# A change to a kernel

A Trainium2 kernel in raw Bass. Each change is traced through the code before it is run; then its result is given, and at the end why.

## The inputs

From the reference program:

~~~python
D_MODEL = 1024
BATCH = 1
SEQ = 512
DEPTH = 1
SSM_WIDTH = D_MODEL // 2
SSM_GROUP = 16
SSM_GROUPS = SSM_WIDTH // SSM_GROUP
SSM_STATE = 64
DT_MIN = 1e-3
DT_MAX = 1e-1
MLA_HEADS = 8
MLA_NOPE = 64
MLA_ROPE = 32
MLA_V = 64
MLA_Q_LORA = 384
MLA_KV_LORA = 256
ROPE_THETA = 10000.0
Q_BLOCK = 128
N_BRANCHES = 2
IN_SPLITS = [SSM_WIDTH,
             SSM_WIDTH + MLA_Q_LORA,
             SSM_WIDTH + MLA_Q_LORA + MLA_KV_LORA,
             SSM_WIDTH + MLA_Q_LORA + MLA_KV_LORA + MLA_ROPE]
IN_WIDTH = SSM_WIDTH + MLA_Q_LORA + MLA_KV_LORA + MLA_ROPE + N_BRANCHES * D_MODEL
MEM_TOKENS = 256
MEM_HEADS = 4
MEM_HEAD_DIM = D_MODEL // MEM_HEADS
PEER_HEADS = 8
PEER_N_KEYS = 128
PEER_EXPERTS = PEER_N_KEYS * PEER_N_KEYS
PEER_KEY_DIM = 256
PEER_HALF = PEER_KEY_DIM // 2
PEER_TOPK = 16
PEER_TOKEN_BLOCK = 128
NORM_EPS = 1e-6
kernel_name = "hybrid_s5_mla_peer_encoder"
~~~

The reference program's inputs, by name, type and shape:

~~~text
x: float32 [1, 512, 1024]
mem: float32 [1, 256, 1024]
positions: int32 [1, 512]
g_mix: float32 [1, 1024]
w_in: float32 [1, 1024, 3232]
b_gate: float32 [1, 2048]
ssm_lam_re: float32 [1, 2, 32, 64]
ssm_lam_im: float32 [1, 2, 32, 64]
ssm_log_dt: float32 [1, 2, 32]
ssm_b_re: float32 [1, 2, 32, 64, 16]
ssm_b_im: float32 [1, 2, 32, 64, 16]
ssm_c_re: float32 [1, 2, 32, 16, 64]
ssm_c_im: float32 [1, 2, 32, 16, 64]
ssm_d: float32 [1, 512]
w_ssm_glu: float32 [1, 512, 2048]
g_q_lora: float32 [1, 384]
w_uq: float32 [1, 384, 768]
g_kv_lora: float32 [1, 256]
w_ukv: float32 [1, 256, 1024]
w_mla_o: float32 [1, 512, 1024]
w_out: float32 [1, 1024, 1024]
g_mem_q: float32 [1, 1024]
g_mem_kv: float32 [1, 1024]
w_mem_q: float32 [1, 1024, 1024]
w_mem_kv: float32 [1, 1024, 2048]
w_mem_o: float32 [1, 1024, 1024]
g_peer: float32 [1, 1024]
w_peer_q: float32 [1, 1024, 2048]
peer_sub_keys: float32 [1, 8, 2, 128, 128]
peer_u: float32 [1, 16384, 1024]
peer_v: float32 [1, 16384, 1024]
g_final: float32 [1024]
~~~

## The kernel

This version passes the check below. Parts that the changes do not touch are left out, as marked.

~~~python
import math
from contextlib import ExitStack
import numpy as np
import concourse.bass as bass
import concourse.mybir as mybir
F32 = mybir.dt.float32
F32R = mybir.dt.float32r
I32 = mybir.dt.int32
U32 = mybir.dt.uint32
ALU = mybir.AluOpType
ACT = mybir.ActivationFunctionType
AX = mybir.AxisListType
P = 128
T, D = 512, 1024
NT, KD = T // P, D // P
EPS = 1e-6
SW, G, CG = 512, 32, 16
CH = P // CG
M = T // CH
LAGS = 2 * CH - 1
GB = 8
NB = G // GB
# ... lines 23 to 59 left out
    c[:, C_ROPE + 3] = 1.0
    c[96:112, C_ROPE + 3] = -1.0
    return c
LATENT_JOBS = [(("cq", 0), 0, 0), (("cq", 1), 0, 128), (("cq", 2), 1, 0),
               (("ckv", 0), 1, 128), (("ckv", 1), 2, 0), (("kr",), 2, 128)]
def psum_jobs():
    j = [("par",), ("vec",)]
    j += [("xT", k) for k in range(KD)] + [("C", 0), ("C", 1)]
    j += [("u", q) for q in range(4)]
# ... lines 69 to 83 stand in the diff
        h, qt = divmod(i, NT)
        if i < NH * NT:
            j.append(("S", i))
        if 2 <= i < NH * NT + 2:
            j.append(("PT", i - 2))
        if qt == 2 and h + 1 < NH:
            j += [("Q", h + 1)] + [("K", h + 1)] * (h % 2)
        if i >= 3 and (i - 3) % NT == NT - 1:
# ... lines 92 to 145 left out
def encoder_layer(nc, x, mem, positions, g_mix, w_in, b_gate, ssm_lam_re, ssm_lam_im, ssm_log_dt,
# ... lines 147 to 150 left out
    with ctx:
# ... lines 152 to 158 left out
        ones = sb("ones", P, P)
# ... lines 160 to 162 left out
        H = sb("H", P, NT, D)
# ... lines 164 to 167 left out
        XN, XNr = shared("XN", NT * D, "XNr")
# ... lines 169 to 172 left out
        R, Rr = shared("R", 28416, "Rr")
        xn = XN[:, :].rearrange("p (t d) -> p t d", t=NT)
        def reg(lo, *shape, base=R, parts=P):
            n = int(np.prod(shape))
            v = base[0:parts, lo:lo + n]
            names = "abcd"[:len(shape)]
            if len(shape) > 1:
                v = v.rearrange(f"p ({' '.join(names)}) -> p {' '.join(names)}",
                                **dict(zip(names, shape)))
            return v
        Hf = H[:, :, :].rearrange("p t d -> p (t d)")
        U = reg(0, G, M)
        cqT, ckvT = reg(2048, 3, T), reg(3584, 2, T)
        VB = [reg(4608, GB, CH, CG), reg(5632, GB, CH, CG)]
        bb = [reg(6656, G, CG), reg(7168, G, CG)]
        Cc = [reg(7680, G, CG), reg(8192, G, CG)]
        EXT = [reg(8704, GB, LAGS, CG), reg(10624, GB, LAGS, CG)]
        Wtmp = reg(27456, NB, CH, CG)
        BT = [reg(12544, GB, P), reg(13568, GB, P)]
# ... lines 192 to 199 stand in the diff
        Craw = [reg(18688, NB, P), reg(19200, NB, P)]
        sm = reg(23296, 96, G)
        krT = reg(26368, T)
        mask = reg(26880, M)
        negC = reg(26944, G, CG)
        parrow = [reg(27456 + 128 * i, P, parts=G) for i in range(4)]
        drow = reg(27968, P, parts=G)
        dtrow = reg(28096, 2, parts=G)
        Wst = [[m[:, at + 1024 * r:at + 1024 * (r + 1)].rearrange("p (g j c) -> p g j c", g=GB, j=CH)
                for r in range(2)] for m, at in ((Hf, 0), (Hf, 2048), (WS, 0), (WS, 2048))]
        ustage = XN[:, 0:2048].rearrange("p (g q c) -> p g q c", g=G, q=4)
        lags = XN[0:CG, 0:GB * LAGS * CG].rearrange("p (g l c) -> p g l c", g=GB, l=LAGS)
        ytok = XN[0:M, :].rearrange("p (j n) -> p j n", j=CH)
        Tre = XN[:, 2048:4096].rearrange("p (g m) -> p g m", g=G)
# ... lines 214 to 225 left out
        lat = [reg(21504, T), reg(22016, T)]
        latsq = Hf[:, 0:5 * T].rearrange("p (k t) -> p k t", k=5)
        mixtmp = [[reg(16384 + 512 * (5 * q + i), T) for i in range(5)] for q in range(2)]
        mixTs = [reg(12288, KD, T, base=Rr), reg(4608, KD, T, base=Rr)]
        memx = reg(0, 2, D)
        memTs = [reg(26368, KD, MT, base=Rr), reg(22528, KD, MT, base=Rr)]
        KmT, Vm = reg(2048, KD, MT), reg(9728, 2, D)
# ... lines 233 to 244 left out
        Vb = [reg(at, D) for at in (10240, 11264, 12288, 13312, 14336, 3072, 7168, 4096, 5120, 6144, 8192, 9216)]
        diag = [reg((19456 if i < 8 else 1024) + P * i, P) for i in range(DRING)]
        gprow = reg(23040, D)
        gfrow = reg(24064, D)
        prod = reg(25088, D)
# ... lines 250 to 267 left out
        junk = reg(17408, D)
        junk1, junk2 = reg(24064, D), reg(19456, D)
        ps = [ctx.enter_context(nc.psum_tensor(f"bank{i}", [P, 512], F32)) for i in range(6)]
        xq = ctx.enter_context(nc.psum_tensor("bank67", [P, D], F32))
# ... lines 272 to 282 left out
        c_dve, c_act, c_pool, c_loop = [sem(n) for n in ("c_dve", "c_act", "c_pool", "c_loop")]
        sq_done, var_done, std_done, xn_done = [sem(n) for n in ("sq_done", "var_done", "std_done", "xn_done")]
        ones_set, zeros_set, par_rows = [sem(n) for n in ("ones_set", "zeros_set", "par_rows")]
        args_done, trig_done, table_done = [sem(n) for n in ("args_done", "trig_done", "table_done")]
        vb_done, ext_done, w_done, s_done, yg_done, pow_done = [
            sem(n) for n in ("vb_done", "ext_done", "w_done", "s_done", "yg_done", "pow_done")]
        decay_set, scanned = sem("decay_set"), sem("scanned")
        lat_sq, lat_var, lat_std, lat_done = [sem(n) for n in ("lat_sq", "lat_var", "lat_std", "lat_done")]
# ... lines 291 to 294 left out
        w_hi, w_lo = sem("w_hi"), sem("w_lo")
        mnegmax, mp_done = sem("mnegmax"), sem("mp_done")
        qw_in, q_filled, q_copied, s_filled, s_copied = [
            sem(n) for n in ("qw_in", "q_filled", "q_copied", "s_filled", "s_copied")]
        idx_ready, gates_neg, gates_exp = [sem(n) for n in ("idx_ready", "gates_neg", "gates_exp")]
        dots, gelu_done, w_ready, diag_done, v_summed = [
            sem(n) for n in ("dots", "gelu_done", "w_ready", "diag_done", "v_summed")]
        acc_taken, final_done = sem("acc_taken"), sem("final_done")
# ... lines 303 to 311 stand in the diff
        def take(pe, key):
            b, n = place[key]
            if n:
                pe.wait_ge(drained[b], n)
            return ps[b]
        def full(key):
            return filled[place[key][0]]
        def await_full(eng, key):
            b, n = place[key]
            eng.wait_ge(filled[b], n + 1)
            return ps[b]
        def empty(key):
            return drained[place[key][0]]
        def await_drained(eng, key):
            b, n = place[key]
            eng.wait_ge(drained[b], n + 1)
        plan = slab_plan()
        slab_no = {k: i for i, (k, _) in enumerate(plan)}
# ... lines 330 to 333 left out
        def slab_parts(key):
# ... lines 335 to 356 left out
            if kind == "mix":
                lo = P * key[1]
                s = slab(key, 4, 3 * P)
                return [(s[:, :, 0:P], rows(w_ssm_glu, lo, lo + P)),
                        (s[:, :, P:2 * P], rows(w_ssm_glu, D + lo, D + lo + P)),
                        (s[:, :, 2 * P:3 * P], rows(w_mla_o, lo, lo + P))]
            if kind == "gates":
                lo = SW + QL + KVL + ROPE + 128 * key[1]
                s = slab(key, 8, 256)
                return [(s[:, :, 0:128], rows(w_in, lo, lo + 128)),
                        (s[:, :, 128:256], rows(w_in, lo + D, lo + D + 128))]
            w, lo = {"out": (w_out, 0), "mk": (w_mem_kv, 0), "mv": (w_mem_kv, D), "mq": (w_mem_q, 0),
# ... lines 369 to 372 left out
        for n, (key, _) in enumerate(plan):
# ... lines 374 to 379 left out
        unit_no = {k: i for i, (k, _, _) in enumerate(units)}
        def unit(key):
# ... lines 382 to 385 left out
            elif kind in ("gs", "gm"):
                src = slab(("gates", i), 8, 256)[:, :, P * (kind == "gm"):P * (kind == "gm") + P]
            elif kind == "mq":
# ... lines 389 to 403 left out
        def await_place(eng, no):
            key, _, whole = units[no]
# ... lines 406 to 409 left out
            elif whole != units[no - 1][2] or key == ("out", 1):
                await_full(eng, units[no - 1 - (key == ("out", 1))][1][-1])
            elif no >= 2:
                await_full(eng, units[no - 2][1][-1])
        qw = slab(("pq", 0), 8, 256)
        Ub = [WS[:, D * i:D * i + D] for i in range(4)] + [reg(15360 + D * i, D) for i in range(4)]
        for n in range(2):
            at = SLAB * (slab_no[("mo", n)] % SLOTS)
            Ub += [slabs[:, at + D * i:at + D * i + D] for i in range(2)]
# ... lines 419 to 421 left out
        def _(sp):
# ... lines 423 to 427 left out
            sp.dma_start(drow[:, 0:CG], ssm_d[0].rearrange("(g c) -> g c", g=G)).then_inc(d_par, 16)
# ... lines 429 to 449 left out
            for q in range(NB):
                await_drained(sp, ("D", q, NB - 1))
                if q:
                    await_full(sp, ("Y", q - 1))
# ... lines 454 to 459 left out
            await_full(sp, ("Y", NB - 1))
# ... lines 461 to 491 left out
        before = [sum(NORMS[:k]) for k in range(6)]
# ... lines 493 to 496 left out
        def _(act):
# ... lines 498 to 502 left out
            def copy_out(key, dst, src, scale=1.0):
                act.activation(dst, src, ACT.Copy, scale=scale).then_inc(empty(key), 1)
            def squares(part, src, scratch, kind=None):
                k, tiles = PARTS[part]
                for t in tiles:
# ... lines 508 to 512 left out
                    settle(act.activation(scratch, src[:, t, :], ACT.Square, accum_out=sumsq(k, t)))
                act.sem_inc(sq_done, 1)
                act.wait_ge(var_done, part + 1)
                lo, hi = 16 * k + tiles[0], 16 * k + tiles[-1] + 1
                act.activation(stat[:, 8 + lo:8 + hi], stat[:, 4 + lo:4 + hi], ACT.Sqrt).then_inc(std_done, 1)
# ... lines 518 to 533 left out
            for d in range(2):
                settle(act.activation(parrow[2][:, 64 * d:64 * d + 64],
                                      dtrow[:, d:d + 1].to_broadcast([G, 64]), ACT.Copy))
            act.activation(parrow[3].rearrange("g (j c) -> g j c", j=CH),
                           drow[:, 0:CG].unsqueeze(1).to_broadcast([G, CH, CG]), ACT.Copy).then_inc(par_rows, 1)
# ... lines 539 to 551 left out
            for q in range(4):
                b = await_full(act, ("u", q))
                copy_out(("u", q), ustage[:, :, q, :], b[:, :].rearrange("p (g c) -> p g c", g=G))
            for q in range(G // 4):
                b = await_full(act, ("uT", q))
                src = b[0:64, :].rearrange("p (g m j) -> p g j m", g=4, j=2)
                settle(act.activation(U[0:64, 4 * q:4 * q + 4, :], src[:, :, 0, :], ACT.Copy))
                copy_out(("uT", q), U[64:128, 4 * q:4 * q + 4, :], src[:, :, 1, :])
            def latent(key):
                dst = krT if key == ("kr",) else (cqT if key[0] == "cq" else ckvT)[:, key[1], :]
                b = await_full(act, key)
                copy_out(key, dst, b[:, :])
            def windows(q):
                act.wait_ge(w_done, q + 1)
                act.wait_ge(zeros_set, 1)
                if q:
                    await_full(act, ("D", q - 1, NB - 1))
                for r, c in enumerate((Cc[0], negC)):
                    w = Wst[q][r]
                    act.activation(EXT[r][:, :, CH - 1, :], c[:, GB * q:GB * q + GB, :], ACT.Copy).then_inc(ext_done, 1)
                    act.activation(EXT[r][0:64, :, CH:, :].rearrange("p g j c -> p g (j c)"),
# ... lines 573 to 585 stand in the diff
                    b = await_full(act, ("D", q, s))
                    copy_out(("D", q, s), lags[:, 2 * s:2 * s + 2, :, :].rearrange("p g l c -> p (g l c)"),
                             b[0:CG, 0:2 * LAGS * CG])
            def decays(q):
                if q:
                    act.wait_ge(scanned, q)
                for g in range(GB):
                    n = GB * q + g
                    ins = act.activation(M8[:, g, :], mask, ACT.Copy, scale=sm[:, 12, n:n + 1])
                ins.then_inc(decay_set, 1)
            def gelu(q):
# ... lines 597 to 624 stand in the diff
                b = await_full(act, ("yt", q))
                for g in range(4):
                    ins = act.activation(ytok[:, :, 64 * q + 16 * g:64 * q + 16 * g + 16],
                                         b[0:M, P * g:P * g + P].rearrange("p (j c) -> p j c", j=CH), ACT.Copy)
                ins.then_inc(empty(("yt", q)), 1)
            for f in range(4):
                b = await_full(act, ("yT", f))
                high(("yT", f), yTs[0][:, f, :].rearrange("p (m j) -> p j m", j=CH),
# ... lines 633 to 649 left out
            def exponentials(i, key, width, bufs, negs, scale, base, tkey):
# ... lines 651 to 654 left out
                act.activation(bufs[i % 2], b[:, 0:width], ACT.Exp, scale=scale,
                               bias=stat[:, base + i % 4:base + i % 4 + 1],
                               accum_out=stat[:, base + 4 + i % 4:base + 5 + i % 4]).then_inc(empty((key, i)), 1)
# ... lines 658 to 684 left out
            for i in range(KD):
# ... lines 686 to 688 left out
                for n, kind in enumerate(("gs", "gm")):
                    b = await_full(act, (kind, i))
                    c = VEC["b_gate"][0] + KD * n + i
                    act.activation(s[1 + n], b[:, :], ACT.Sigmoid,
                                   bias=vec[:, c:c + 1]).then_inc(empty((kind, i)), 1)
                    split(4 * i + 2 + n)
                b = await_full(act, ("gate", i))
                act.activation(s[0], b[:, :], ACT.Sigmoid).then_inc(empty(("gate", i)), 1)
# ... lines 697 to 739 left out
            def early_features(t):
# ... lines 741 to 744 left out
                ins.then_inc(empty(("p0", t, 0)), 1)
# ... lines 746 to 759 left out
            def query_in(g, t):
                if g == 0:
                    for b in (6, 7):
                        act.wait_ge(drained[b], uses[b])
# ... lines 764 to 800 left out
            def final_root(t):
                act.wait_ge(var_done, len(PARTS) + t + 1)
                act.activation(stat[:, 72 + t:73 + t], stat[:, 68 + t:69 + t], ACT.Sqrt).then_inc(std_done, 1)
# ... lines 804 to 832 left out
        def _(dve):
            own = [0]
            def step(ins):
                own[0] += 1
                ins.then_inc(c_dve, 1)
                dve.wait_ge(c_dve, own[0])
            def tt(out, a, b, op):
                step(dve.tensor_tensor(out, a, b, op))
            def signal(ins, s, n):
                ins.then_inc(s, 1)
                dve.wait_ge(s, n)
            highs = [0]
            def low(key, dst, src, hi, scale=None):
                highs[0] += 1
                dve.wait_ge(x_hi, highs[0])
                if scale is None:
                    ins = dve.tensor_tensor(dst, src, hi, ALU.subtract)
                else:
                    ins = dve.scalar_tensor_tensor(dst, src, scale, hi, ALU.mult, ALU.subtract)
                ins.then_inc(empty(key), 1)
# ... lines 853 to 857 left out
            def split(no):
# ... lines 859 to 864 left out
                dve.tensor_tensor(lo, src, hi, ALU.subtract).then_inc(w_lo, 1)
            def normalise(part, src, dst):
# ... lines 867 to 869 left out
                dve.tensor_scalar(stat[:, 4 + lo:4 + hi], stat[:, lo:hi], 1.0 / D, EPS,
                                  ALU.mult, ALU.add).then_inc(var_done, 1)
# ... lines 872 to 876 left out
            def reduce_turns(src, dst, n, turn=0.0, angle=0.0):
                step(dve.tensor_scalar(n, src, 1.0 / TWO_PI, turn, ALU.mult, ALU.add))
                step(dve.tensor_scalar(n, n, ROUND, -ROUND, ALU.add, ALU.add))
                step(dve.scalar_tensor_tensor(dst, n, -PI_HI, src, ALU.mult, ALU.add))
                step(dve.scalar_tensor_tensor(dst, n, -PI_MID, dst, ALU.mult, ALU.add))
                step(dve.scalar_tensor_tensor(dst, n, -PI_LO, dst, ALU.mult, ALU.add))
                step(dve.tensor_scalar(dst, dst, angle, PI_CLAMP, ALU.add, ALU.min))
                step(dve.tensor_scalar(dst, dst, -PI_CLAMP, None, ALU.max))
            b = await_full(dve, ("par",))
            dve.tensor_copy(sm[:, 0:4, :].rearrange("p a g -> p (a g)"), b[:, 0:4 * G]).then_inc(empty(("par",)), 1)
# ... lines 887 to 892 left out
            dve.sem_inc(args_done, 1)
# ... lines 894 to 897 left out
            dve.tensor_copy(vec[:, :], b[:, 0:NVEC]).then_inc(empty(("vec",)), 1)
            await_drained(dve, ("vec",))
            for k in range(1, KD, 2):
                b = await_full(dve, ("xT", k))
                c = VEC["g_mix"][0] + k
                dve.tensor_scalar(FT[:, k, :], b[:, :], vec[:, c:c + 1], None, ALU.mult).then_inc(empty(("xT", k)), 1)
# ... lines 904 to 911 left out
            def cmul(o, a, b, tmp):
                tt(tmp[0], a[0], b[0], ALU.mult)
                tt(tmp[1], a[1], b[1], ALU.mult)
                tt(o[0], tmp[0], tmp[1], ALU.subtract)
                tt(tmp[0], a[0], b[1], ALU.mult)
                tt(tmp[1], a[1], b[0], ALU.mult)
                tt(o[1], tmp[0], tmp[1], ALU.add)
            n = 1
            while n < CH:
                def span(r, lo, m):
                    return sm[:, 16 + 9 * r + lo:16 + 9 * r + lo + m, :]
                top = [pw(r, n).unsqueeze(1).to_broadcast([P, n, G]) for r in range(2)]
# ... lines 924 to 934 left out
            step(dve.tensor_scalar(sm[:, 94, :], pw(0, 1), -1.0, None, ALU.add))
            tt(sm[:, 78, :], lre, lre, ALU.mult)
            tt(sm[:, 79, :], lim, lim, ALU.mult)
            tt(sm[:, 80, :], sm[:, 78, :], sm[:, 79, :], ALU.add)
# ... lines 939 to 941 left out
            tt(sm[:, 84, :], sm[:, 82, :], sm[:, 83, :], ALU.add)
# ... lines 943 to 945 left out
            tt(sm[:, 85, :], sm[:, 82, :], sm[:, 83, :], ALU.subtract)
            tt(sm[:, 85, :], sm[:, 85, :], sm[:, 81, :], ALU.mult)
            dve.wait_ge(d_ssm, 16 * 8)
            fr, fi = (sm[:, 84 + r, :].unsqueeze(2).to_broadcast([P, G, CG]) for r in range(2))
            tg = [t.rearrange("p (g c) -> p g c", g=G) for t in t4]
# ... lines 951 to 954 left out
            tt(bb[0], tg[0], tg[1], ALU.subtract)
            tt(bb[1], tg[2], tg[3], ALU.add)
            await_drained(dve, ("C", 0))
            await_drained(dve, ("C", 1))
            signal(dve.tensor_scalar(negC, Cc[1], -1.0, None, ALU.mult), pow_done, 1)
            def contributions(q):
                gs = slice(GB * q, GB * q + GB)
                if q:
                    await_full(dve, ("bT", q - 1, 1, 1))
                pr, pi = (sm[:, 34 + 8 * r:42 + 8 * r, gs].rearrange("p k g -> p g k").unsqueeze(3)
                          .to_broadcast([P, GB, CH, CG]) for r in range(2))
                br, bi = (bb[r][:, gs, :].unsqueeze(2).to_broadcast([P, GB, CH, CG]) for r in range(2))
                tt(ta, pr, br, ALU.mult)
                tt(tb, pi, bi, ALU.mult)
                signal(dve.tensor_tensor(VB[0], ta, tb, ALU.subtract), vb_done, 2 * q + 1)
                tt(ta, pr, bi, ALU.mult)
                tt(tb, pi, br, ALU.mult)
                signal(dve.tensor_tensor(VB[1], ta, tb, ALU.add), vb_done, 2 * q + 2)
            def outputs(q):
                gs = slice(GB * q, GB * q + GB)
                b = await_full(dve, ("Y", q))
                skip = t4[0].rearrange("p (g m) -> p g m", g=GB)
                tt(skip, U[:, gs, :], dsk[:, gs].unsqueeze(2).to_broadcast([P, GB, M]), ALU.mult)
                dve.tensor_tensor(U[:, gs, :], b[:, :].rearrange("p (g m) -> p g m", g=GB), skip,
                                  ALU.add).then_inc(empty(("Y", q)), 1)
                await_drained(dve, ("Y", q))
            def scaled_latents(k):
                first, n, src, name = ((0, 2, ckvT, "g_kv_lora"), (2, 3, cqT, "g_q_lora"))[k]
                dve.wait_ge(lat_std, k + 1)
                step(dve.reciprocal(lat[k], lat[k]))
                for m in range(n):
                    c = VEC[name][0] + m
# ... lines 987 to 1024 stand in the diff
                        dve.tensor_scalar(lat[k], b[:, :], 1.0 / n, EPS, ALU.mult, ALU.add).then_inc(empty(key), 1)
                        await_drained(dve, key)
                        dve.sem_inc(lat_var, 1)
                    scaled_latents(0)
                if q:
                    outputs(q - 1)
            outputs(NB - 1)
            scaled_latents(1)
# ... lines 1033 to 1039 left out
            step(dve.tensor_scalar(tB, tC, 1.0 / TWO_PI, cst[:, C_ROPE + 1:C_ROPE + 2], ALU.mult, ALU.add))
            step(dve.tensor_scalar(tB, tB, ROUND, -ROUND, ALU.add, ALU.add))
            step(dve.scalar_tensor_tensor(tA, tB, -PI_HI, tC, ALU.mult, ALU.add))
            step(dve.scalar_tensor_tensor(tA, tB, -PI_MID, tA, ALU.mult, ALU.add))
            step(dve.scalar_tensor_tensor(tA, tB, -PI_LO, tA, ALU.mult, ALU.add))
            step(dve.tensor_scalar(tA, tA, cst[:, C_ROPE + 2:C_ROPE + 3], PI_CLAMP, ALU.add, ALU.min))
            signal(dve.tensor_scalar(tA, tA, -PI_CLAMP, None, ALU.max), rope_arg, 1)
            dve.wait_ge(rope_sin, 1)
            step(dve.tensor_scalar(TAB, TAB, cst[:, C_ROPE + 3:C_ROPE + 4], None, ALU.mult))
            def turn(src, dsts):
                step(dve.tensor_tensor(tA[64:96, :], src[64:96, :], TAB[64:96, :], ALU.mult))
                step(dve.tensor_tensor(tB[64:96, :], src[96:128, :], TAB[96:128, :], ALU.mult))
                return [dve.tensor_tensor(d[64:96, :], tA[64:96, :], tB[64:96, :], ALU.add) for d in dsts]
# ... lines 1053 to 1055 left out
            def head_in(h):
                await_drained(dve, ("Q", h))
                signal(turn(QT[h % 2], [QT[h % 2]])[0], qk_done, h + 1)
            def row_max(i, key, width, negs, scale, base):
                b = await_full(dve, (key, i))
                c = stat[:, base + i % 4:base + i % 4 + 1]
                step(dve.tensor_reduce(c, b[:, 0:width], AX.X, ALU.max))
# ... lines 1063 to 1069 left out
            for i in range(NH * NT + 3):
# ... lines 1071 to 1074 left out
                if 2 <= i < NH * NT + 2:
                    h, qt = divmod(i - 2, NT)
                    if qt % 2 == 0:
# ... lines 1078 to 1080 left out
                        dve.tensor_copy(PT[h % 2][:, :, P * qt:P * qt + P],
                                        b[:, :].rearrange("p (k q) -> p k q", k=NT)).then_inc(empty(("PT", i - 2)), 1)
# ... lines 1083 to 1089 left out
                if i % 4 == 1 and 5 <= i <= 17:
                    k = 2 * (i // 4 - 1)
                    dve.wait_ge(f_hi, i // 4)
                    dve.tensor_tensor(FTs[1][:, k:k + 2, :], FT[:, k:k + 2, :], FTs[0][:, k:k + 2, :],
                                      ALU.subtract).then_inc(f_lo, 1)
# ... lines 1095 to 1098 left out
            for i in range(KD):
# ... lines 1100 to 1104 left out
                dve.tensor_tensor(s[3], b[:, :], s[0], ALU.mult).then_inc(empty(("val", i)), 1)
# ... lines 1106 to 1111 left out
                dve.tensor_tensor(s[4], b[:, :], s[2], ALU.mult).then_inc(empty(("mla", i)), 1)
                await_drained(dve, ("mla", i))
                tt(s[4], s[3], s[4], ALU.add)
                step(dve.tensor_copy(mixTs[0][:, i, :], s[4]))
                dve.tensor_tensor(mixTs[1][:, i, :], s[4], mixTs[0][:, i, :], ALU.subtract).then_inc(mix_done, 1)
                split(4 * i + 5)
            def mixed_in():
                for n in range(4):
                    for p in range(2):
                        b = await_full(dve, ("out", n, p))
                        h = H[:, 2 * p:2 * p + 2, 256 * n:256 * n + 256]
                        dve.tensor_tensor(h, b[:, :].rearrange("p (t n) -> p t n", t=2), h,
                                          ALU.add).then_inc(empty(("out", n, p)), 1)
# ... lines 1125 to 1134 left out
            for n in range(4):
                b = await_full(dve, ("Km", n))
                dve.tensor_copy(KmT[:, 2 * n:2 * n + 2, :].rearrange("p m t -> p (m t)"), b[:, :]).then_inc(empty(("Km", n)), 1)
                split(unit_no[("mk", 0)] + n + 2)
            for n in range(4):
                b = await_full(dve, ("Vm", n))
                dve.tensor_copy(Vm[:, :, 256 * n:256 * n + 256],
                                b[:, :].rearrange("p (t n) -> p t n", t=2)).then_inc(empty(("Vm", n)), 1)
                split(unit_no[("mv", 0)] + n + 2)
            low_features("g_mem_q", "hT", hTs, T)
            def attend(i):
# ... lines 1146 to 1149 left out
                if 2 <= i < MH * NT + 2:
# ... lines 1151 to 1154 left out
                    dve.tensor_copy(PTm[h % 2][:, :, P * qt:P * qt + P],
                                    b[:, 0:MT].rearrange("p (k q) -> p k q", k=2)).then_inc(empty(("PTm", i - 2)), 1)
# ... lines 1157 to 1164 left out
            def mem_out(*pieces):
                for t, n in pieces:
                    b = await_full(dve, ("mo", t, n))
                    h = H[:, t, 256 * n:256 * n + 256]
                    dve.tensor_tensor(h, b[:, 0:256], h, ALU.add).then_inc(empty(("mo", t, n)), 1)
# ... lines 1170 to 1177 left out
            def early_features(t):
# ... lines 1179 to 1182 left out
                ins.then_inc(empty(("p0", t, 1)), 1)
# ... lines 1184 to 1200 left out
            def scores(h, first=False):
# ... lines 1202 to 1206 left out
                dve.sem_inc(s_copied, 1)
            def topk(t):
# ... lines 1209 to 1211 left out
                lstep(dve.tensor_tensor(cand.rearrange("p (a b) -> p a b", a=TOPK),
                                        tv[:, 0, :].unsqueeze(2).to_broadcast([P, TOPK, TOPK]),
                                        tv[:, 1, :].unsqueeze(1).to_broadcast([P, TOPK, TOPK]), ALU.add))
                top16(cand, cand1, cv, cpos)
                lstep(dve.tensor_scalar(nmx, cv[:, 0:1], -1.0, None, ALU.mult))
                dve.sem_inc(gates_neg, 1)
# ... lines 1218 to 1224 left out
                lstep(dve.tensor_reduce(isel, eq, AX.X, ALU.add))
                lstep(dve.scalar_tensor_tensor(idx[t], isel[:, 0:16], float(NK), isel[:, 16:32], ALU.mult, ALU.add))
                dve.sem_inc(idx_ready, 1)
# ... lines 1228 to 1231 left out
            def dot_products(g, t, slots=range(TOPK)):
                for s in slots:
# ... lines 1234 to 1236 left out
                    dve.tensor_tensor_reduce(prod, Ub[i % URING], xq[:, :], 1.0, 0.0, ALU.mult, ALU.add,
                                             act_row[:, s:s + 1]).then_inc(dots, 1)
                    dve.wait_ge(dots, g * TOPK + (s + 1))
            def weights(g, t):
                dve.wait_ge(gelu_done, g + 1)
                lstep(dve.tensor_tensor(wgt[t % 2], gel, gate[t % 2], ALU.mult))
                dve.sem_inc(w_ready, 1)
            def take_sum(g, t):
                dve.wait_ge(v_summed, (g + 1) * TOPK)
                for n in range(2):
                    h = H[:, t, 512 * n:512 * n + 512]
                    lstep(dve.tensor_tensor(h, ps[2 * (t % 2) + n][:, :], h, ALU.add))
                dve.sem_inc(acc_taken, 1)
# ... lines 1250 to 1263 left out
            def final_variance(t):
                step(dve.tensor_tensor_reduce(prod, H[:, t, :], H[:, t, :], 1.0, 0.0, ALU.mult, ALU.add, sumsq(4, t)))
                dve.tensor_scalar(stat[:, 68 + t:69 + t], sumsq(4, t), 1.0 / D, EPS, ALU.mult, ALU.add).then_inc(var_done, 1)
# ... lines 1267 to 1271 left out
            def early_scores(t):
                b = await_full(dve, ("s0", t))
                lstep(dve.tensor_copy(SC[:, t, :, :], b[:, 0:2 * NK].rearrange("p (s n) -> p s n", s=2)))
                dve.sem_inc(empty(("s0", t)), 1)
# ... lines 1276 to 1320 left out
        def _(pe):
# ... lines 1322 to 1327 left out
            def product(key, groups, ready=None):
                b = take(pe, key)
                for m, (dst, terms) in enumerate(groups(b)):
                    for n, (lhs, rhs) in enumerate(terms):
                        if ready and m == 0 and n * KD % len(terms) == 0:
                            ready(n * KD // len(terms))
                        last = pe.matmul(dst, lhs, rhs, start=(n == 0), stop=(n == len(terms) - 1))
                last.then_inc(full(key), 1)
# ... lines 1336 to 1345 left out
            turn(("par",), lambda b: [(b[:, G * i:G * i + G], parrow[i]) for i in range(4)])
# ... lines 1347 to 1352 left out
            for r in range(2):
                turn(("C", r), lambda b: [(b[:, columns(q)], Craw[r][:, q, :]) for q in range(NB)])
# ... lines 1355 to 1357 left out
            for q in range(4):
                product(("u", q), lambda b: [
                    (b[:, 256 * n:256 * n + 256],
                     [(by_step[k][:, q, :], slab(("u", n), 8, 256)[:, k, :]) for k in range(KD)])
                    for n in range(2)], None if q else lambda k: await_drained(pe, ("xT", k)))
            for q in range(4):
                await_drained(pe, ("u", q))
            for q in range(G // 4):
                turn(("uT", q), lambda b: [
                    (b[0:64, columns(g)], ustage[:, 4 * q + g, :, :].rearrange("p q c -> p (q c)")) for g in range(4)])
            def latent(key, s, at):
# ... lines 1369 to 1381 stand in the diff
                        (b[0:CG, LAGS * CG * g:LAGS * CG * (g + 1)],
                         [(bb[r][:, GB * q + 2 * s + g, :],
                           EXT[r][:, 2 * s + g, :, :].rearrange("p l c -> p (l c)")) for r in range(2)])
                        for g in range(2)])
            def chunk_inputs(q):
                for r in range(2):
                    for s in range(2):
                        await_drained(pe, ("bT", q, r, s))
                for r in range(2):
# ... lines 1391 to 1413 stand in the diff
                wre, wim = (Wst[q][r].rearrange("p g j c -> p g (j c)") for r in range(2))
# ... lines 1415 to 1420 stand in the diff
            for q in range(G // 4):
                await_drained(pe, ("yt", q))
            for f in range(4):
                turn(("yT", f), lambda b: [(b[:, M * j:M * j + M], ytok[:, j, columns(f)]) for j in range(CH)])
            pe.wait_ge(lat_done, 2)
            await_slab(pe, ("ukv",))
            ukv = slab(("ukv",), 2, 1024)
            for kt in range(NT):
                product(("V", kt), lambda b: [
                    (b[:, :], [(ckvT[:, k, columns(kt)], ukv[:, k, 512:1024]) for k in range(2)])])
            pe.wait_ge(lat_done, 5)
            pe.wait_ge(d_wuq, 16 * 9)
            def head_in(h):
                product(("Q", h), lambda b: [(b[:, :], [(wuq[:, k, h, :], cqT[:, k, :]) for k in range(3)])])
                if h % 2 == 0:
                    product(("K", h), lambda b: [
                        (b[:, :], [(ukv[:, k, NOPE * h:NOPE * h + P], ckvT[:, k, :]) for k in range(2)])])
# ... lines 1438 to 1441 left out
            for i in range(NH * NT + 3):
                h, qt = divmod(i, NT)
                if i < NH * NT:
# ... lines 1445 to 1447 left out
                    product(("S", i), lambda b: [(b[:, :], [(QT[h % 2][0:QD, columns(qt)], KT[h % 4][0:QD, :])])])
# ... lines 1449 to 1453 left out
                if i >= 3 and (i - 3) % NT == NT - 1:
# ... lines 1455 to 1457 left out
                    product(("O", g), lambda b: [
# ... lines 1459 to 1461 left out
            for i in range(KD):
                if i == 0:
                    pe.wait_ge(f_lo, 4)
                for kind in ("gs", "gm"):
                    pe.wait_ge(w_lo, unit_no[(kind, i)] + 1)
                    w = unit((kind, i))[1]
                    product((kind, i), lambda b: [(b[:, :], three(lambda a, k: w[a][:, k, :],
# ... lines 1469 to 1471 left out
                for n, key in enumerate((("val", i), ("gate", i))):
                    product(key, lambda b: [(b[:, :], three(lambda a, k: w[a][:, k, columns(n)],
# ... lines 1474 to 1479 left out
                product(("mla", i), lambda b: [(b[:, :], three(lambda a, k: w[a][:, k, :],
# ... lines 1481 to 1483 left out
            for n in range(4):
                pe.wait_ge(w_lo, unit_no[("out", n)] + 1)
                w = unit(("out", n))[1]
                for p in range(2):
                    first = (n, p) == (0, 0)
                    product(("out", n, p), lambda b: [
# ... lines 1490 to 1495 left out
            for n in range(4):
                pe.wait_ge(w_lo, unit_no[("mk", n)] + 1)
                w = unit(("mk", n))[1]
                product(("Km", n), lambda b: [
# ... lines 1500 to 1502 left out
            for n in range(4):
                pe.wait_ge(w_lo, unit_no[("mv", n)] + 1)
                w = unit(("mv", n))[1]
                product(("Vm", n), lambda b: [
# ... lines 1507 to 1515 left out
            def memory_query(m):
                pe.wait_ge(w_lo, unit_no[("mq", m)] + 1)
                w = unit(("mq", m))[1]
                product(("Qm", m), lambda b: [(b[:, :], three(lambda a, k: w[a][:, k, :],
                                                              lambda a, k: hTs[a][:, k, :])(KD, m == 0))],
                        None if m else lambda k: await_drained(pe, ("hT", k)))
            def attend(i):
                h, qt = divmod(i, NT)
                if i < MH * NT:
# ... lines 1525 to 1527 left out
                    product(("Sm", i), lambda b: [
# ... lines 1529 to 1532 left out
                if i >= 3 and (i - 3) % NT == NT - 1:
# ... lines 1534 to 1536 left out
                    for d in range(2):
                        product(("Om", g, d), lambda b: [
# ... lines 1539 to 1549 left out
            def mem_out(t, n):
# ... lines 1551 to 1555 left out
                product(("mo", t, n), lambda b: [(b[:, 0:256], [(OmT[t][:, k, :], w[:, k, :]) for k in range(KD)])],
# ... lines 1557 to 1561 left out
            def early_query(t):
                product(("q0", t), lambda b: [
# ... lines 1564 to 1566 left out
                product(("s0", t), lambda b: [
# ... lines 1568 to 1621 left out
            def head(h, first=False, last=False):
                for t in range(NT):
# ... lines 1624 to 1626 left out
                    elif first and t == 1:
                        queries(h + 1, 1)
                        between = {3: lambda: scores(h + 1, 0), TOPK // 2: lambda: scores(h + 1, 1)}
                    elif more:
# ... lines 1631 to 1635 left out
            for b in range(8):
                pe.wait_ge(drained[b], uses[b])
# ... lines 1638 to 1646 left out
        def _(pool):
            own = [0]
            def step(ins):
                own[0] += 1
                ins.then_inc(c_pool, 1)
                pool.wait_ge(c_pool, own[0])
            def tt(out, a, b, op):
                step(pool.tensor_tensor(out, a, b, op))
            pool.memset(ones[:, :], 1.0).then_inc(ones_set, 1)
            for r, w in enumerate((ssm_c_re, ssm_c_im)):
                for d in range(2):
                    pool.dma_start(Craw[r][:, :, 64 * d:64 * d + 64],
                                 w[0, d].rearrange("(b g) c p -> (g c) b p", b=NB)).then_inc(d_ssm, 16)
# ... lines 1660 to 1668 left out
            pool.sem_inc(zeros_set, 1)
# ... lines 1670 to 1673 left out
            def square(dst, src):
# ... lines 1675 to 1677 left out
                tt(dst[0], t0, t1, ALU.subtract)
                tt(t0, src[0], src[1], ALU.mult)
                tt(dst[1], t0, t0, ALU.add)
# ... lines 1681 to 1689 left out
            def table_level(n):
                w = 1 << n
                tmp = [WS[:, 1024 * i:1024 * i + G * w].rearrange("p (g m) -> p g m", g=G) for i in range(2)]
                lr, li = (levels[n][r].unsqueeze(2).to_broadcast([P, G, w]) for r in range(2))
                tr, tim = Tre[:, :, 0:w], Tim[:, :, 0:w]
                tt(tmp[0], tr, lr, ALU.mult)
                tt(tmp[1], tim, li, ALU.mult)
                tt(Tre[:, :, w:2 * w], tmp[0], tmp[1], ALU.subtract)
                tt(tmp[0], tr, li, ALU.mult)
                tt(tmp[1], tim, lr, ALU.mult)
                tt(Tim[:, :, w:2 * w], tmp[0], tmp[1], ALU.add)
            def output_matrices(q):
                for half in range(2):
                    lo = GB * q + NB * half
                    gs, ws = slice(lo, lo + NB), slice(NB * half, NB * half + NB)
                    pr, pi = (sm[:, 50 + 8 * r:58 + 8 * r, gs].rearrange("p k g -> p g k").unsqueeze(3)
                              .to_broadcast([P, NB, CH, CG]) for r in range(2))
                    cr, ci = (c[:, gs, :].unsqueeze(2).to_broadcast([P, NB, CH, CG]) for c in (Cc[0], negC))
                    wre, wim = (w[:, ws] for w in Wst[q])
                    tt(wre, pr, cr, ALU.mult)
                    tt(Wtmp, pi, ci, ALU.mult)
                    tt(wre, wre, Wtmp, ALU.add)
                    tt(wim, pr, ci, ALU.mult)
# ... lines 1713 to 1725 stand in the diff
                                        in_offset=bass.IndirectOffsetOnAxis(ap=ix[:, s:s + 1], axis=0)).then_inc(signal, 16)
            def u_row(g, t, s):
                i = g * TOPK + s
                if i >= URING:
                    pool.wait_ge(dots, i - (URING - 1))
                gather(Ub[i % URING], peer_u, idx[t], s, ld_u[i % URING])
            def v_row(g, t, s):
                i = g * TOPK + s
# ... lines 1734 to 1772 left out
def kernel(**inputs):
# ... lines 1774 to 1776 left out
    arrays = {n: np.ascontiguousarray(inputs[n]) for n in NAMES}
# ... lines 1778 to 1782 left out
    out = nc.dram_tensor("out_0", (1, T, D), F32, kind="ExternalOutput").ap()
# ... lines 1784 to 1786 left out
~~~

## The check

Each version is built for the chip and then run in the instruction-level simulator with its race detector on. The run must end, and the outputs must be finite and agree with the reference within bounds. A version can fail by a data race, a semaphore race, a deadlock, NaN or inf, wrong values, a read of memory that it has not written, or a refusal by the build. The simulator fills memory that was never written with NaN and refuses most reads of bytes that still belong to an earlier tile.

## Change 1, to the kernel above

~~~diff
--- before.py
+++ after.py
@@ -69,15 +69,16 @@
     j += [("uT", q) for q in range(G // 4)]
     def latents(n):
         return [key for key, _, _ in LATENT_JOBS[2 * n:2 * n + 2]]
-    def prep(b):
-        return [("bT", b, r, s) for r in range(2) for s in range(2)] + [("D", b, s) for s in range(NB)]
-    j += latents(0) + prep(0) + [("X", 0, 0), ("X", 0, 1)]
-    for b in range(NB):
-        if b + 1 < NB:
-            j += latents(b + 1) + prep(b + 1) + [("X", b + 1, 0), ("X", b + 1, 1)]
-        else:
-            j += [("kvn",), ("qn",)]
-        j += [("Y", b)]
+    def turned(b):
+        return [("bT", b, r, s) for r in range(2) for s in range(2)]
+    def lagged(b):
+        return [("D", b, s) for s in range(NB)]
+    def inputs(b):
+        return [("X", b, 0), ("X", b, 1)]
+    j += latents(0) + turned(0) + inputs(0) + latents(1) + turned(1) + lagged(0) + inputs(1)
+    j += latents(2) + [("Y", 0)] + turned(2) + lagged(1) + inputs(2)
+    j += [("Y", 1)] + lagged(2) + turned(3) + lagged(3) + inputs(3)
+    j += [("Y", 2), ("kvn",), ("qn",), ("Y", 3)]
     j += [("yt", q) for q in range(G // 4)] + [("yT", f) for f in range(4)]
     j += [("V", kt) for kt in range(NT)] + [("Q", 0), ("K", 0)]
     for i in range(NH * NT + 3):
@@ -192,8 +193,6 @@
         DTm = reg(14592, GB, P)
         t4 = [reg(16640 + 512 * i, GB * M) for i in range(4)]
         ta, tb = reg(16640, GB, CH, CG), reg(17664, GB, CH, CG)
-        Z = [reg(18688, GB * M), reg(19200, GB * M)]
-        Zs = [reg(15616, GB * M), reg(16128, GB * M)]
         Sst = [reg(19712, GB, M), reg(20224, GB, M)]
         M8 = reg(20736, GB, M)
         Tim = reg(21248, G, M)
@@ -303,9 +302,19 @@
         xg_done, x_in = sem("xg_done"), sem("x_in")
         jobs = psum_jobs()
         tail = jobs.index(("mo", 0, 0))
-        place, uses = {}, [0] * 8
+        scan = (jobs.index(LATENT_JOBS[0][0]), jobs.index(("Y", NB - 1)))
+        place, uses, turn_of = {}, [0] * 8, 0
         for i, k in enumerate(jobs):
-            b = i % 8 if i < tail else (i - tail) % 6
+            if scan[0] <= i <= scan[1]:
+                if k[0] == "X":
+                    b = 6 + k[2]
+                elif k[0] == "Y":
+                    b = 5
+                else:
+                    b = turn_of % 5
+                    turn_of += 1
+            else:
+                b = i % 8 if i < tail else (i - tail) % 6
             place[k] = (b, uses[b])
             uses[b] += 1
         assert len(place) == len(jobs)
@@ -573,13 +582,14 @@
                                    w[0:64, :, 0:CH - 1, :].rearrange("p g j c -> p g (j c)"), ACT.Copy).then_inc(ext_done, 1)
                     act.activation(EXT[r][64:128, :, 0:CH - 1, :].rearrange("p g j c -> p g (j c)"),
                                    w[64:128, :, 1:, :].rearrange("p g j c -> p g (j c)"), ACT.Copy).then_inc(ext_done, 1)
-            def block_prep(q):
+            def inputs_prep(q):
                 if q:
                     await_full(act, ("X", q - 1, 1))
                 for r in range(2):
                     for s in range(2):
                         b = await_full(act, ("bT", q, r, s))
                         copy_out(("bT", q, r, s), BT[r][:, 4 * s:4 * s + 4, :].rearrange("p g n -> p (g n)"), b[:, :])
+            def lags_out(q):
                 if q:
                     act.wait_ge(d_within, 16 * CH * q)
                 for s in range(NB):
@@ -597,28 +607,39 @@
                 await_drained(act, ("Y", q))
                 yq = U[:, GB * q:GB * q + GB, :]
                 act.activation(yq, yq, ACT.Gelu_apprx_tanh).then_inc(yg_done, 1)
-            for key, _, _ in LATENT_JOBS[0:2]:
-                latent(key)
+            def latents(n):
+                for key, _, _ in LATENT_JOBS[2 * n:2 * n + 2]:
+                    latent(key)
+            latents(0)
+            inputs_prep(0)
+            act.wait_ge(zeros_set, 1)
+            decays(0)
             windows(0)
-            decays(0)
-            block_prep(0)
-            for q in range(NB):
-                if q + 1 < NB:
-                    windows(q + 1)
-                    for key, _, _ in LATENT_JOBS[2 * q + 2:2 * q + 4]:
-                        latent(key)
-                    block_prep(q + 1)
-                    decays(q + 1)
-                else:
-                    for m in range(3):
-                        act.activation(latsq[:, m, :], cqT[:, m, :], ACT.Square).then_inc(lat_sq, 1)
-                    for m in range(2):
-                        act.activation(latsq[:, 3 + m, :], ckvT[:, m, :], ACT.Square).then_inc(lat_sq, 1)
-                    for k in range(2):
-                        act.wait_ge(lat_var, k + 1)
-                        act.activation(lat[k], lat[k], ACT.Sqrt).then_inc(lat_std, 1)
-                if q:
-                    gelu(q - 1)
+            latents(1)
+            inputs_prep(1)
+            lags_out(0)
+            decays(1)
+            latents(2)
+            windows(1)
+            inputs_prep(2)
+            lags_out(1)
+            decays(2)
+            windows(2)
+            lags_out(2)
+            inputs_prep(3)
+            windows(3)
+            decays(3)
+            lags_out(3)
+            for m in range(3):
+                act.activation(latsq[:, m, :], cqT[:, m, :], ACT.Square).then_inc(lat_sq, 1)
+            for m in range(2):
+                act.activation(latsq[:, 3 + m, :], ckvT[:, m, :], ACT.Square).then_inc(lat_sq, 1)
+            gelu(0)
+            gelu(1)
+            for k in range(2):
+                act.wait_ge(lat_var, k + 1)
+                act.activation(lat[k], lat[k], ACT.Sqrt).then_inc(lat_std, 1)
+            gelu(2)
             gelu(NB - 1)
             act.wait_ge(s_done, 4 * NB)
             for q in range(G // 4):
@@ -987,38 +1008,39 @@
                     signal(dve.scalar_tensor_tensor(src[:, m, :], src[:, m, :], vec[:, c:c + 1], lat[k],
                                                     ALU.mult, ALU.mult), lat_done, first + m + 1)
             contributions(0)
-            dve.wait_ge(table_done, 1)
             for q in range(NB):
                 if q + 1 < NB:
                     contributions(q + 1)
                 gs = slice(GB * q, GB * q + GB)
                 tc, ts = (t[:, gs, :].rearrange("p g m -> p (g m)") for t in (Tre, Tim))
-                xr = await_full(dve, ("X", q, 0))
-                xi = await_full(dve, ("X", q, 1))
-                tt(t4[0], xr[:, :], tc, ALU.mult)
-                tt(t4[2], xr[:, :], ts, ALU.mult)
-                dve.sem_inc(empty(("X", q, 0)), 1)
-                tt(t4[1], xi[:, :], ts, ALU.mult)
-                tt(t4[3], xi[:, :], tc, ALU.mult)
-                dve.sem_inc(empty(("X", q, 1)), 1)
-                tt(Z[0], t4[0], t4[1], ALU.add)
-                tt(Z[1], t4[3], t4[2], ALU.subtract)
+                if q == 0:
+                    dve.wait_ge(table_done, 1)
+                xr = await_full(dve, ("X", q, 0))[:, :]
+                xi = await_full(dve, ("X", q, 1))[:, :]
+                tt(t4[0], xr, tc, ALU.mult)
+                tt(xr, xr, ts, ALU.mult)
+                tt(t4[1], xi, tc, ALU.mult)
+                tt(xi, xi, ts, ALU.mult)
+                tt(xi, t4[0], xi, ALU.add)
+                tt(xr, t4[1], xr, ALU.subtract)
                 m8 = M8.rearrange("p g m -> p (g m)")
                 dve.wait_ge(decay_set, q + 1)
-                step(dve.tensor_tensor_scan(Zs[0], m8, Z[0], 0.0, ALU.mult, ALU.add))
-                signal(dve.tensor_tensor_scan(Zs[1], m8, Z[1], 0.0, ALU.mult, ALU.add), scanned, q + 1)
-                tt(t4[0], Zs[0], tc, ALU.mult)
-                tt(t4[1], Zs[1], ts, ALU.mult)
-                tt(t4[2], Zs[0], ts, ALU.mult)
-                tt(t4[3], Zs[1], tc, ALU.mult)
+                step(dve.tensor_tensor_scan(xi, m8, xi, 0.0, ALU.mult, ALU.add))
+                signal(dve.tensor_tensor_scan(xr, m8, xr, 0.0, ALU.mult, ALU.add), scanned, q + 1)
+                tt(t4[0], xi, tc, ALU.mult)
+                tt(t4[1], xr, tc, ALU.mult)
+                tt(xr, xr, ts, ALU.mult)
+                tt(xi, xi, ts, ALU.mult)
                 if q:
                     await_full(dve, ("Y", q - 1))
-                tv4 = [t.rearrange("p (g m) -> p g m", g=GB) for t in t4]
+                tv4 = [t.rearrange("p (g m) -> p g m", g=GB) for t in (t4[0], xr, t4[1], xi)]
                 for r, op in ((0, ALU.subtract), (1, ALU.add)):
                     for lo, dst, src in ((0, slice(1, M), slice(0, M - 1)), (64, slice(0, M - 1), slice(M - 2, None, -1))):
                         dve.tensor_tensor(Sst[r][lo:lo + 64, :, dst], tv4[2 * r][lo:lo + 64, :, src],
                                           tv4[2 * r + 1][lo:lo + 64, :, src], op).then_inc(s_done, 1)
                 dve.wait_ge(s_done, 4 * (q + 1))
+                for r in range(2):
+                    dve.sem_inc(empty(("X", q, r)), 1)
                 if q == NB - 1:
                     for k, (key, n) in enumerate(((("kvn",), KVL), (("qn",), QL))):
                         b = await_full(dve, key)
@@ -1369,13 +1391,14 @@
                 await_slab(pe, ("c", s))
                 w = slab(("c", s), 8, 256)
                 product(key, lambda b: [(b[:, :], [(w[:, k, at:at + 128], FT[:, k, :]) for k in range(KD)])])
-            def block_prep(q):
+            def turned(q):
                 pe.wait_ge(vb_done, 2 * (q + 1))
                 for r in range(2):
                     for s in range(2):
                         turn(("bT", q, r, s), lambda b: [
                             (b[:, columns(g)], VB[r][:, 4 * s + g, :, :].rearrange("p j c -> p (j c)"))
                             for g in range(4)])
+            def lagged(q):
                 pe.wait_ge(ext_done, 6 * (q + 1))
                 for s in range(NB):
                     product(("D", q, s), lambda b: [
@@ -1391,23 +1414,10 @@
                     product(("X", q, r), lambda b: [
                         (b[lo:lo + 64, M * g:M * g + M], [(BT[r][:, g, lo:lo + 64], U[:, GB * q + g, ::way])])
                         for lo, way in ((0, 1), (64, -1)) for g in range(GB)])
-            for entry in LATENT_JOBS[0:2]:
-                latent(*entry)
-            block_prep(0)
-            for q in range(G // 4):
-                await_drained(pe, ("uT", q))
-            chunk_inputs(0)
-            for q in range(NB):
-                if q + 1 < NB:
-                    for entry in LATENT_JOBS[2 * q + 2:2 * q + 4]:
-                        latent(*entry)
-                    block_prep(q + 1)
-                    chunk_inputs(q + 1)
-                else:
-                    pe.wait_ge(lat_sq, 5)
-                    pe.wait_ge(ones_set, 1)
-                    product(("kvn",), lambda b: [(b[:, :], [(ones[:, :], latsq[:, 3 + m, :]) for m in range(2)])])
-                    product(("qn",), lambda b: [(b[:, :], [(ones[:, :], latsq[:, m, :]) for m in range(3)])])
+            def latents(n):
+                for entry in LATENT_JOBS[2 * n:2 * n + 2]:
+                    latent(*entry)
+            def block_outputs(q):
                 pe.wait_ge(d_within, 16 * CH * (q + 1))
                 pe.wait_ge(w_done, q + 1)
                 pe.wait_ge(s_done, 4 * (q + 1))
@@ -1415,6 +1425,31 @@
                 product(("Y", q), lambda b: [
                     (b[:, M * g:M * g + M], [(DTm[:, g, :], U[:, GB * q + g, :]), (wre[:, g, :], Sst[0][:, g, :]),
                                              (wim[:, g, :], Sst[1][:, g, :])]) for g in range(GB)])
+            latents(0)
+            turned(0)
+            for q in range(G // 4):
+                await_drained(pe, ("uT", q))
+            chunk_inputs(0)
+            latents(1)
+            turned(1)
+            lagged(0)
+            chunk_inputs(1)
+            latents(2)
+            block_outputs(0)
+            turned(2)
+            lagged(1)
+            chunk_inputs(2)
+            block_outputs(1)
+            lagged(2)
+            turned(3)
+            lagged(3)
+            chunk_inputs(3)
+            block_outputs(2)
+            pe.wait_ge(lat_sq, 5)
+            pe.wait_ge(ones_set, 1)
+            product(("kvn",), lambda b: [(b[:, :], [(ones[:, :], latsq[:, 3 + m, :]) for m in range(2)])])
+            product(("qn",), lambda b: [(b[:, :], [(ones[:, :], latsq[:, m, :]) for m in range(3)])])
+            block_outputs(3)
             pe.wait_ge(yg_done, NB)
             for q in range(G // 4):
                 turn(("yt", q), lambda b: [(b[0:M, columns(g)], U[:, 4 * q + g, :]) for g in range(4)])
@@ -1713,13 +1748,11 @@
                     tt(Wtmp, pi, cr, ALU.mult)
                     tt(wim, wim, Wtmp, ALU.subtract)
                 pool.sem_inc(w_done, 1)
-            for n in range(5):
+            for n in range(6):
                 table_level(n)
+            pool.sem_inc(table_done, 1)
             pool.wait_ge(pow_done, 1)
-            output_matrices(0)
-            table_level(5)
-            pool.sem_inc(table_done, 1)
-            for q in range(1, NB):
+            for q in range(NB):
                 output_matrices(q)
             def gather(dst, table, ix, s, signal):
                 pool.indirect_dma_start(out=dst, out_offset=None, in_=table,
~~~

### Trace

1. Hunks in order.
- `psum_jobs`: scan jobs are split into `turned`, `lagged`, `inputs` and reordered.
- Registers: `Z` and `Zs` are dropped.
- `place`: inside the scan X goes to banks 6/7, Y to bank 5, the rest to 0..4 in turn.
- ACT: `block_prep` is split; latents, windows, inputs, lags, decays, squares and gelus are resequenced, and `zeros_set` is awaited before `decays(0)`.
- DVE: the `table_done` wait moves after `contributions(1)`; the scan runs in place in the X banks, which are released at block end.
- PE: split and resequenced to match.
- Pool: `table_level(5)` and `table_done` move ahead of the `pow_done` wait and `output_matrices(0)`.

2. Does the job list keep its set? Old and new both hold 6 latents, 16 bT, 16 D, 8 X, 4 Y, kvn and qn: 52 jobs. Hence `i % 8` for every later job is unchanged, and `uses` is recomputed from `place`. The assertion on lengths still holds.

3. Does PE fill each bank in list order? Banks 0..4, list: latents0, bT0, latents1, bT1, D0, latents2, bT2, D1, D2, bT3, D3, kvn, qn. PE calls: `latents(0)`, `turned(0)`, `latents(1)`, `turned(1)`, `lagged(0)`, `latents(2)`, `turned(2)`, `lagged(1)`, `lagged(2)`, `turned(3)`, `lagged(3)`, kvn, qn. These agree. ACT drains the first 38 in the same order, DVE the last two. kvn is number 38, bank 3 (before it bT(3,1,1), number 33); qn is bank 4 (before it D(3,0), number 34). Y and X each follow q order. Every fill n waits for drain n, so no increment can stand in for another.

4. Deadlock, first trips. PE X0 needs bT0 drained by `inputs_prep(0)`, then D0 needs `ext_done` 6 from `windows(0)`, which needs `w_done` 1. Pool reaches that after six table levels and `pow_done`, which DVE signals before `contributions(0)`. DVE block 0 needs bT(0,1,1), X0, `table_done` and `decay_set` 1; ACT gives the last before `windows(0)`. No cycle. X1 on PE waits for X0 drained, at the end of DVE block 0, which at q=0 waits for no Y.

5. Middle trips. DVE block 1 waits for Y0 before writing `Sst`, and only then releases X1. Does X2 come after Y0 on PE? Yes: `block_outputs(0)` precedes `chunk_inputs(2)`. Y0 needs `d_within` 128, and SP's batch 0 needs D(0,3) drained by `lags_out(0)`, which ACT reaches before `decays(1)`. Y1 needs bank 5 drained by `outputs(0)`, at the end of DVE block 1. It also needs `d_within` 256: SP batch 1 waits for D(1,3) drained and Y0 full, both earlier. `decays(2)` needs `scanned` 2, which needs only X1 and `decay_set` 2.

6. Last trips. `windows(3)` needs D(2,3) full; `lagged(2)` precedes `turned(3)` on PE, while ACT's `inputs_prep(3)` precedes `windows(3)`. bT3 does not need `windows(3)`, and `lagged(3)` does, with `ext_done` 24. `decays(3)` needs `scanned` 3, so X2 only. `lags_out(3)` needs `d_within` 384: SP batch 2 waits for D(2,3) and Y1, both before. X3 needs X2 drained, which needs Y1 full, already issued. Y2 needs `outputs(1)` and `s_done` 12.

7. The tail: kvn needs `lat_sq` 5. ACT then runs `gelu(0)`, `gelu(1)`, drained in DVE blocks 1 and 2, before it awaits `lat_var`. DVE block 3 gets kvn and qn, raises `lat_var`, and takes `lat_std` 1 from ACT. `outputs(2)` follows and frees bank 5 for Y3, the last PE item. `gelu(2)` stands after the square roots, so that ring does not close.

8. `latsq` is `Hf[:, 0:2560]`, over `Wst[0]` (0..2047) and part of `Wst[1]`, which Y0 and Y1 read. The squares used to follow `gelu(1)`; now they precede it. Is the order lost? `lags_out(3)` waits for `act.wait_ge(d_within, 16 * CH * q)`, 384, and SP issues that third batch only after `await_full(sp, ("Y", q - 1))` with q=2, Y1. The overwrite is ordered. The squares' own inputs, last written in `latents(2)`, are ordered through the reuse of those banks by PE and ACT's later waits.

9. In-place arithmetic. t0=xr·tc, xr=xr·ts, t1=xi·tc, xi=xi·ts; then xi=t0+xi is the old Z[0], and xr=t1−xr the old Z[1]. After the scans xi is Zs[0] and xr is Zs[1]. Then t0=Zs0·tc, t1=Zs1·tc, xr=Zs1·ts, xi=Zs0·ts. The list `(t4[0], xr, t4[1], xi)` gives Zs0·tc − Zs1·ts and Zs1·tc + Zs0·ts, as before.

10. Operand legality: the Trainium skill's PSUM page allows VectorE fp32 writes to PSUM and at most one tensor input from there. Each instruction here has one of xr/xi and an SBUF partner (`tc`, `ts`, `t4`, `m8`). The `Sst` writes pair `t4[0]` with xr and `t4[1]` with xi, both at the same start partition. The scan's output coincides exactly with its input. Every dependent pair has `step` or `signal` between.

11. Could PE hit banks 6/7 while DVE is still in them? Release is `dve.sem_inc(empty(("X", q, r)), 1)` after `dve.wait_ge(s_done, 4 * (q + 1))`, so the four reading instructions have completed. X matmuls are single-term groups with start set, so bits left from DVE writes do not matter; the PSUM page says VectorE writes leave them alone.

12. `contributions(1)` ahead of `table_done`: it writes ta/tb and `VB`, which `contributions(0)` already wrote before that wait, and it awaits bT(0,1,1). Nothing new is exposed.

13. `table_level(5)` earlier: its levels were usable with no code but `output_matrices(0)` in between. It widens the temporaries to WS 512..1023 and 1536..2047; `Tre` and `Tim` columns are interleaved with those the lower levels already write. Any earlier users of WS would be in omitted lines. Wst[0] lies in Hf, so the swap itself conflicts with nothing.

14. `decays(0)` no longer follows `w_done`. It reads `mask` and `sm[:, 12]`. DVE writes before `contributions(0)` are ordered through `vb_done`, bT0 full and `inputs_prep(0)`; pool's fills before `pool.sem_inc(zeros_set, 1)` by the new wait. The writer of row 12 is in omitted lines; a pool write after `zeros_set` would be uncovered, but nothing printed shows one.

15. BT, EXT, DTm, VB and `lags` reuse keep their guards: X(q−1), D(q−1,3), Y(q−1), bT(q−1,1,1), `d_within`. `Craw` shared bytes with `Z`, so dropping `Z` only removes a conflict.

16. Weighing: no printed line fails. The riskiest new access is `latsq` over `Wst`, closed by the `d_within` wait in `lags_out(3)`, with row 12 of `sm` and the WS temporaries as residual doubt. The forecast is that the version passes.

Verdict before the run: it passes the check (chance of passing: 86 in 100).

### Result

The version passed the check. It also gave the right result on a Trainium2 chip.

## Why change 1 passed

A near version failed with a data race:

~~~text
RaceCondition: Single-core race (core 0)
READ(R) without proper synchronization with prior op WRITE(R) which is Pool instruction #14, but this READ is only synchronized with Pool instructions through #4.
Prior Instruction I-14310 :  PL Memset out=[dt.float32@R_set+26880:[[28416, 128], [1, 64]]] mode=Const constant=1065353216  update:S[c_pool]++1
Current Instruction I-360 : ACT Activation out=[dt.float32@R_set+20736:[[28416, 128], [1, 64]]] in=[dt.float32@R_set+26880:[[28416, 128], [1, 64]], 0, dt.float32@R_set+23680:[[28416, 128], [1, 1]], 0] func=ActivationFunctionType.Copy 
~~~

From that version to this one:

~~~diff
--- before.py
+++ after.py
@@ -613,4 +613,5 @@
             latents(0)
             inputs_prep(0)
+            act.wait_ge(zeros_set, 1)
             decays(0)
             windows(0)
~~~

The easiest place to break was ACT's reorder. The kernel before the change ran `windows(0)` first, and its `act.wait_ge(zeros_set, 1)` covered `decays(0)` behind it. The change puts `decays(0)` ahead of `windows(0)`, so that cover goes. The added `act.wait_ge(zeros_set, 1)` in front of `decays(0)` restores it: Pool raises the semaphore with `pool.sem_inc(zeros_set, 1)` after its fills.

The near version lacks exactly this line. Its message names the pair: Pool's Memset I-14310 (Pool #14) writes R_set+26880, 64 wide, which is `mask = reg(26880, M)`. ACT's I-360 reads it with scale at R_set+23680 (23296 + 12·32, row 12 of `sm`, n=0) and writes R_set+20736, `M8` for g=0: the first instruction of `decays(0)`. That read was synchronised only through Pool #4.

The rule comes from the message and the overview skill page: engines run in parallel and are ordered only by semaphores. The memset line itself is left out of the print.

The in-place scan also holds: `xr` and `xi` are released only after `dve.wait_ge(s_done, 4 * (q + 1))`, and each instruction takes one tensor input from PSUM, as the PSUM page requires.

The trace in hindsight. Step 14 decided it: "pool's fills before `pool.sem_inc(zeros_set, 1)` by the new wait" is the ordering whose absence the message reports. Step 16 ranked `latsq` above it.

False steps:
- Step 13: "no code but `output_matrices(0)` in between". The old code also had `pool.wait_ge(pow_done, 1)` between levels 4 and 5.
- Step 6: "`scanned` 3, so X2 only". DVE also awaits `decay_set` 3 and bT(2,1,1).
- Step 5: "needs only X1 and `decay_set` 2". `contributions(2)` also awaits bT(1,1,1).

Those extra waits are met earlier on ACT or PE, so no ring forms.

Steps 13 and 14 rested on left-out lines (any earlier WS users, the writer of row 12). The pass settles both doubts for the simulator, and the chip run gave the right result.

To carry over. When a call is moved ahead of another on the same engine, list the semaphore waits inside the call it used to follow, and check that each buffer it reads from another engine still has such a wait in front of it.
